# A change to a kernel

A Trainium2 kernel in Tile. Each change is traced through the code before it is run; then its result is given, and at the end why.

## The inputs

From the reference program:

~~~python
D_MODEL = 1024
BATCH = 1
SEQ = 1024
DEPTH = 1
GRID_W = 64
CTX_LEN = 256
HEAD_DIM = 64
N_Q_HEADS = 8
N_KV_HEADS = 2
GROUP = N_Q_HEADS // N_KV_HEADS
WINDOW = 128
BLOCK = 128
ROPE_THETA = 10000.0
N_FOURIER_GROUPS = 4
FOURIER_GROUP_CH = 128
FOURIER_W = N_FOURIER_GROUPS * FOURIER_GROUP_CH
Q_W = N_Q_HEADS * HEAD_DIM
KV_W = N_KV_HEADS * HEAD_DIM
IN_W = Q_W + 2 * KV_W + FOURIER_W + 2 * D_MODEL
D_FF = 2816
CONV_WIDTH = 3
EPS = 1e-6
NEG = -1e30
kernel_name = "hybrid_swa_fnet_convffn_dit_block"
_drawn_inputs = setup_inputs
def setup_inputs(seed: int = 0) -> dict:
    key = jax.random.key(seed)
    ks = jax.random.split(key, 19)
    f32 = jnp.float32
    D = D_MODEL
    def nrm(k, shape, s):
        return jax.random.normal(k, shape, f32) * s
    return {
        'x': nrm(ks[0], (BATCH, SEQ, D), 1.0),
        'c': nrm(ks[1], (BATCH, D), 1.0),
        'ctx': nrm(ks[2], (BATCH, CTX_LEN, D), 1.0),
        'c_ctx': nrm(ks[3], (D,), 1.0),
        'w_mod': nrm(ks[4], (DEPTH, D, 6 * D), 0.5 * D ** -0.5),
        'b_mod': nrm(ks[5], (DEPTH, 6 * D), 0.01),
        'g_pre1': 1.0 + nrm(ks[6], (DEPTH, D), 0.05),
        'g_post1': 1.0 + nrm(ks[7], (DEPTH, D), 0.05),
        'g_pre2': 1.0 + nrm(ks[8], (DEPTH, D), 0.05),
        'g_post2': 1.0 + nrm(ks[9], (DEPTH, D), 0.05),
        'w_in': nrm(ks[10], (DEPTH, D, IN_W), D ** -0.5),
        'sink': nrm(ks[11], (DEPTH, N_Q_HEADS), 0.5),
        'w_pa': nrm(ks[12], (DEPTH, Q_W, D), Q_W ** -0.5),
        'w_pf': nrm(ks[13], (DEPTH, FOURIER_W, D), FOURIER_W ** -0.5),
        'w_out': nrm(ks[14], (DEPTH, D, D), D ** -0.5),
        'w_up': nrm(ks[15], (DEPTH, D, 2 * D_FF), D ** -0.5),
        'conv_w': nrm(ks[16], (DEPTH, CONV_WIDTH, D_FF), CONV_WIDTH ** -0.5),
        'conv_b': nrm(ks[17], (DEPTH, D_FF), 0.01),
        'w_down': nrm(ks[18], (DEPTH, D_FF, D), D_FF ** -0.5),
    }
def setup_inputs(seed=0):
    import zlib
    import numpy as np
    out = dict(_drawn_inputs(seed))
    spreads = {}
    factors = {'b_mod': 3.678,
     'g_pre1': 3.364,
     'g_post1': 3.702,
     'g_pre2': 2.998,
     'g_post2': 3.798,
     'sink': 64.0,
     'conv_b': 28.297}
    for name, (base, spread) in spreads.items():
        noise = np.random.default_rng([zlib.crc32(name.encode()), seed]).standard_normal(out[name].shape)
        drawn = base * np.exp(spread * noise) if base else spread * noise
        out[name] = __import__('jax').numpy.asarray(drawn.astype(out[name].dtype))
    for name, factor in factors.items():
        out[name] = (out[name] * factor).astype(out[name].dtype)
    return out
~~~

## The kernel

This version passes the check below. Parts that the changes do not touch are left out, as marked.

~~~python
import math
from contextlib import ExitStack
import numpy as np
import concourse.bass as bass
import concourse.tile as tile
from concourse import mybir
from concourse._compat import with_exitstack
F = mybir.dt.float32
R = mybir.dt.float32r
AF = mybir.ActivationFunctionType
ALU = mybir.AluOpType
AX = mybir.AxisListType
P = 128
D = 1024
S = 1024
L = 256
NT = S // P
KT = D // P
NH, NKV, HD, GRP = 8, 2, 64, 4
FF = 2816
NF = FF // P
EPS = 1e-6
# ... lines 23 to 27 left out
def fbits(ap):
    return ap.bitcast(F)
@with_exitstack
def block_kernel(ctx: ExitStack, tc: tile.TileContext, t: dict, out: bass.AP, dbg: dict):
    nc = tc.nc
    PSUM = bass.MemoryType.PSUM
    def pool(name, bufs=1, side=None, space=None):
# ... lines 35 to 39 left out
        return tc.alloc_tile_pool(name=name, bufs=bufs, reuse_waits="tile", **kw) if space != bass.MemoryType.DRAM else tc.alloc_tile_pool(name=name, bufs=bufs, space=space)
# ... lines 41 to 43 left out
    def dscr(name, shape, dtype=F):
        return dram.tile(shape, dtype, tag=name, name=name)
    def s(name, dtype=F):
        return spool.tile([P, 512], dtype, tag="s", name=name, bufs=40)
    load = nc.sync.dma_start
    store = nc.sync.dma_start
    copy = nc.scalar.copy
    def tt(out, a, b, op, eng=None):
        return (eng or nc.vector).tensor_tensor(out=out, in0=a, in1=b, op=op)
    def add(out, a, b, eng=None):
        return tt(out, a, b, ALU.add, eng)
    def sub(out, a, b, eng=None):
        return tt(out, a, b, ALU.subtract, eng)
    def mul(out, a, b, eng=None):
        return tt(out, a, b, ALU.mult, eng)
# ... lines 59 to 67 left out
    load(out=ident, in_=t["ident"])
# ... lines 69 to 85 left out
    def tiny(name, n, bufs=4, dtype=F):
        return small.tile([P, n], dtype, tag=f"ty{n}", name=name, bufs=bufs)
    def rstd_of(parts, name, fill=None):
# ... lines 89 to 91 left out
        sq = tiny(f"sq{name}", 1, 16)
# ... lines 93 to 96 left out
        nc.vector.reciprocal(out=r, in_=sq)
        n1 = tiny(f"n1{name}", 1, 16)
# ... lines 99 to 103 left out
    def rstd_steps(parts, name):
        v, sq, r, n1, r2 = (tiny(f"{n}{name}", 1, 16) for n in ("v", "sq", "r", "n1", "r2"))
        def one():
            add(v, parts[:, 0:1], parts[:, 1:2])
            nc.vector.tensor_scalar(out=v, in0=v, scalar1=1.0 / D, scalar2=EPS, op0=ALU.mult, op1=ALU.add)
            nc.scalar.activation(out=sq, in_=v, func=AF.Sqrt)
        def two():
            nc.vector.reciprocal(out=r, in_=sq)
            nc.vector.scalar_tensor_tensor(out=n1, in0=r, scalar=v, in1=r, op0=ALU.mult, op1=ALU.mult)
            nc.vector.tensor_scalar(out=n1, in0=n1, scalar1=-0.5, scalar2=1.5, op0=ALU.mult, op1=ALU.add)
            mul(r2, r, n1)
        return one, two, r2
    def transpose8(xn, psf, name):
        res = []
        for kh in range(2):
# ... lines 119 to 124 left out
    OPS = ("B11", "B21", "T2", "T1", "T3", "T4n", "B22")
    def hb_tiles(hp, ops, n, ta="ha", tb="hb"):
        res = {}
# ... lines 128 to 132 left out
    def hb_puts(hb, o, srcs, eng=None):
# ... lines 134 to 136 left out
    def hb_part(hb, o, cs, k0, k1, eng=None):
# ... lines 138 to 146 left out
    STA = {"P1": "A11", "P2": "A12", "P3": "S4", "P4": "A22", "P5": "S1", "P6": "S2", "P7": "S3"}
# ... lines 148 to 157 left out
    def wino(pairs, items, psf, hooks, slots=False, seng=None):
        st = [dict() for _ in pairs]
        seng = seng or [nc.gpsimd]
        def ready(j):
            return isinstance(pairs[j][0], dict)
        def do_fetch(j, p):
            ld, _, nm, _, nk = pairs[j]
# ... lines 165 to 177 left out
        def do_load(j, keys=("A11", "A21", "A12", "A22")):
            ld, _, nm, _, nk = pairs[j]
# ... lines 180 to 199 left out
        def do_conv(j, p, eng=None):
# ... lines 201 to 242 left out
        due = {}
        def at_item(k, *fns):
            due.setdefault(k, []).extend(fns)
        def flush(k):
            fns = due.pop(k, [])
            for fn in fns:
                for n, f in fn() or ():
                    if n:
                        at_item(k + n, f)
                    else:
                        fns.append(f)
# ... lines 254 to 341 left out
        if slots:
            return run2, ahead, flush, due, do_load, do_conv, do_add, mm, evac2, st
        return run, lead, main, do_load, do_conv, do_add, mm, evac, after, st
    psA = pool("psA", 1, space=PSUM)
    def ps(name):
        return psA.tile([P, 512], F, tag="ps", name=name, bufs=8)
    for r0 in range(0, VROWS, P):
        nr = min(P, VROWS - r0)
        vt = s(f"vt{r0}")
        load(out=vt[:nr, :P], in_=t["vecs"][r0:r0 + nr, :])
        pv = ps(f"pv{r0}")
        nc.tensor.transpose(pv[:, :nr], vt[:nr, :P], ident[:nr, :nr])
        copy(vec[:, r0:r0 + nr], pv[:, :nr])
    nc.scalar.activation(out=sv, in_=vec[:, VC:VC + 16], func=AF.Sigmoid)
    nc.scalar.activation(out=small.tile([P, 1], F, name="warm"), in_=sv[:, 0:1], func=AF.Sqrt, scale=0.0)
    mul(sv, sv, vec[:, VC:VC + 16])
    hbp = pool("hb1", 1, side="right")
    hb = hb_tiles(hbp, ("B11", "T1"), 4, "ga", "gb")
# ... lines 360 to 368 left out
    def wm_load(k, c0):
        wm = misc.tile([P, 512], F, tag="wm", name=f"wm{c0}_{k}", bufs=6)
        load(out=wm, in_=w_mod[k * P:(k + 1) * P, c0:c0 + 512])
# ... lines 372 to 374 left out
    def x_load(tk):
        xs[tk] = [s(f"x{tk}{i}") for i in range(2)]
        for i in range(2):
            load(out=xs[tk][i], in_=x_in[tk * P:(tk + 1) * P, i * 512:(i + 1) * 512])
    def wm_quarter(a, q, k):
        load(out=a.rearrange("p (w c) -> p w c", w=2),
             in_=w_mod[k * P:(k + 1) * P, :2 * D].rearrange("p (w c) -> p w c", w=2)[:, :, q * 256:(q + 1) * 256])
    def wm_stage(q):
        for k in range(KT):
            i = q % 2 * 8 + k
            if i == 15:
                a = misc.tile([P, 512], F, tag="wm", name=f"wm{q}", bufs=6)
            else:
                if i % 3 == 0:
                    st_.append(hbp.tile([P, 3, 512], F, tag="ha", name=f"ws{q}{i}", bufs=10))
# ... lines 390 to 393 left out
    def x_square(tk):
        if tk % 2 == 0:
            xss[tk] = tiny(f"ss{tk}", 4, 16)
# ... lines 397 to 400 left out
    def x_norm(tk, fill=()):
        fill = list(fill)
        def between():
            if fill:
                fill.pop(0)()
        ss, nm = xss[tk], f"x{tk}"
        v, sq, r, n1 = (tiny(f"{n}{nm}", 2, 8) for n in ("v", "sq", "r", "n1"))
        add(v, ss[:, 0:4:2], ss[:, 1:4:2])
        nc.vector.tensor_scalar(out=v, in0=v, scalar1=1.0 / D, scalar2=EPS, op0=ALU.mult, op1=ALU.add)
        nc.scalar.activation(out=sq, in_=v, func=AF.Sqrt)
        between()
        nc.vector.reciprocal(out=r, in_=sq)
        mul(n1, r, r)
        mul(n1, n1, v)
        between()
        nc.vector.tensor_scalar(out=n1, in0=n1, scalar1=-0.5, scalar2=1.5, op0=ALU.mult, op1=ALU.add)
        mul(r, r, n1)
# ... lines 418 to 421 left out
    def x_scale(tk, h, eng):
        if eng is None:
            nc.scalar.activation(out=xs[tk][h], in_=xs[tk][h], func=AF.Identity, scale=xr_[tk])
        else:
            eng.tensor_scalar(out=xs[tk][h], in0=xs[tk][h], scalar1=xr_[tk], scalar2=1.0, op0=ALU.mult, op1=ALU.mult)
    def affine(out, src, kh, eng, ks):
        for k in ks:
            a, b = ax[:, 0, kh * 4 + k:kh * 4 + k + 1], sx[:, 0, kh * 4 + k:kh * 4 + k + 1]
            o, i = out[:, k * P:(k + 1) * P], src[:, k * P:(k + 1) * P]
            if eng is None:
                nc.scalar.activation(out=o, in_=i, func=AF.Identity, scale=a, bias=b)
            else:
                eng.tensor_scalar(out=o, in0=i, scalar1=a, scalar2=b, op0=ALU.mult, op1=ALU.add)
# ... lines 435 to 437 left out
    def x_raw(tk):
        hraw[tk, 1] = s(f"hr{tk}1")
        copy(hraw[tk, 1], pt[tk][1])
    def x_first(tk, ks=range(4), kh=0, eng=None):
        if ks[0] == 0:
            hraw[tk, kh] = s(f"hr{tk}{kh}")
        affine(hraw[tk, kh], pt[tk][kh], kh, eng, ks)
    def x_second(tk, ks, eng):
        affine(hraw[tk, 1], hraw[tk, 1], 1, eng, ks)
# ... lines 447 to 464 left out
    def mod_vec(q):
        k0, ks = 2 * q, slice(2 * q, 2 * q + 2)
        for c in range(2):
            add(sx[:, c, ks], modp[q][:, c:4:2], vec[:, VSH1 + k0:VSH1 + k0 + 2])
            add(ax[:, c, ks], modp[q][:, 4 + c:8:2], vec[:, VSC1 + k0:VSC1 + k0 + 2])
            nc.vector.scalar_tensor_tensor(out=ax[:, c, ks], in0=ax[:, c, ks], scalar=1.0, in1=vec[:, VG1 + k0:VG1 + k0 + 2],
                                           op0=ALU.add, op1=ALU.mult)
    w_in = t["w_in"]
    ropet = [[misc.tile([P, 512], F, tag=f"rope{i}{h}", name=f"rope{i}{h}") for h in range(2)] for i in range(2)]
    def rope_load():
        for i in range(2):
            for h in range(2):
                load(out=ropet[i][h], in_=t["rope"][i, :, h * 512:(h + 1) * 512])
    SWAP = [(i + 16) % 32 for i in range(32)]
    def w_quads(w, c1, c2):
        def ld(key, q):
            c, kh = (c1, c2)[int(key[1]) - 1], int(key[2]) - 1
            load(out=q.rearrange("p (k c) -> p k c", k=4),
                 in_=w[kh * 512:(kh + 1) * 512, c:c + P].rearrange("(k p) c -> p k c", p=P))
        return ld
    def raw_evac(post, name):
        def ev(q, pst, sn):
            d = s(f"c{q}_{name}")
            if sn is None:
                copy(d, pst)
            else:
                add(d, pst, sn)
            return lambda: post(q // 10 - 1, q % 10 - 1, d)
        return ev
    def rope_split(src, h, name, dst, r):
        sh = s(f"sh{name}")
        nc.vector.stream_shuffle(sh, src, SWAP)
        mul(sh, sh, ropet[1][h], nc.gpsimd)
        mul(src, src, ropet[0][h])
        add(src, src, sh, nc.gpsimd)
        def done():
            hi, lo = s(f"rh{name}", R), s(f"rl{name}", R)
            split(hi, lo, src)
            for d, part in zip(dst, (hi, lo)):
                store(out=d[r:r + P, h * 512:(h + 1) * 512], in_=fbits(part))
        return done
    def post_kv(m, h, d):
        if m == 0:
            return rope_split(d, h, f"k{h}", (kh_d, kl_d), 0)
        store(out=v_d[:, h * 512:(h + 1) * 512], in_=d)
# ... lines 510 to 513 left out
    def post_g(j):
        def post(m, h, d):
            nc.scalar.activation(out=d, in_=d, func=AF.Sigmoid)
            return lambda: store(out=(sga_d, sgf_d)[m][j * P:(j + 1) * P, h * 512:(h + 1) * 512], in_=d) and None
# ... lines 518 to 529 left out
    for j in range(6):
        pairs.append(g_pair(j))
        if j == 2:
            pairs.append(w_in_pair(K0, V0, post_kv, "kv"))
        if j in (2, 4):
            pairs.append(w_in_pair(Q0 + (j - 2) * P, Q0 + (j - 1) * P, post_q(j - 2), f"q{j - 2}"))
# ... lines 536 to 539 left out
    def at(k, *fns):
        hooks.setdefault(k, []).extend(fns)
    def gate_rows(i, h):
        def fetch():
            bt, gp = s(f"bt{i}{h}"), s(f"gp{i}{h}")
            load(out=bt, in_=t["rows"][2 * i:2 * i + 1, h * 512:(h + 1) * 512].to_broadcast([P, 512]))
            load(out=gp, in_=t["rows"][2 * i + 1:2 * i + 2, h * 512:(h + 1) * 512].to_broadcast([P, 512]))
            gtr[i, h] = bt, gp
        def done(rows):
# ... lines 549 to 552 left out
            mul(bt, bt, gp)
        def keep():
            store(out=gt_d[i, :, h * 512:(h + 1) * 512], in_=gtr[i, h][0])
        return fetch, done, keep
    gtr = {}
    def col_vec(w, h):
        def done(rows):
# ... lines 560 to 565 left out
            else:
                add(a2[:, ks], pc[:, :4], vec[:, VSC2 + h * 4:VSC2 + h * 4 + 4])
                nc.vector.scalar_tensor_tensor(out=a2[:, ks], in0=a2[:, ks], scalar=1.0, in1=vec[:, VG2 + h * 4:VG2 + h * 4 + 4],
                                               op0=ALU.add, op1=ALU.mult)
# ... lines 570 to 574 left out
    def ada_load(g, ks, spare=True):
        for k in ks:
            if k < 6 and spare:
                if k % 3 == 0:
                    st_.append(hbp.tile([P, 3, 512], F, tag="ha", name=f"wa{g}{k}", bufs=10))
                wmt[g, k] = st_[-1][:, k % 3, :]
                load(out=wmt[g, k], in_=w_mod[k * P:(k + 1) * P, groups[g][0]:groups[g][0] + 512])
# ... lines 582 to 589 left out
    def ada_copy(g):
        rows = s(f"ac{g}")
        copy(rows, rowp[g])
        rowp[g] = rows
    def ada_done(k, g):
        fetch, done, keep = groups[g][1]
        if fetch:
            at(k, fetch)
            at(k + 6, keep)
        at(k + 3, lambda: done(rowp[g]))
    for g in range(6):
        ada_done(17 + 2 * g, g)
    for g in (6, 7):
        k0 = 28 + (g - 6) * 10
        for k in range(KT):
            at(k0 + k, lambda g=g, k=k: ada_load(g, (k,), False))
        at(k0 + 8, lambda g=g: ada_rows(g, 0))
        at(k0 + 12, lambda g=g: (ada_rows(g, 1), ada_copy(g)))
        ada_done(k0 + 13, g)
    hcr, hc, cxt, wkv = {}, {}, {}, {}
    def ctx_load(i):
        cxt[i] = [s(f"cx{i}{h}") for h in range(2)]
        for h in range(2):
            load(out=cxt[i][h], in_=t["ctx"][i * P:(i + 1) * P, h * 512:(h + 1) * 512])
    def ctx_norm(i):
        xt = cxt[i]
        ss = tiny(f"css{i}", 2, 8)
# ... lines 617 to 622 left out
    def ctx_turn(i):
        for kh, pt in enumerate(transpose8(cxt[i], ps, f"c{i}")):
            for k in range(4):
                kk = kh * 4 + k
# ... lines 627 to 630 left out
                if kh == 0:
                    nc.scalar.activation(out=o, in_=pt[:, k * P:(k + 1) * P], func=AF.Identity, scale=a, bias=b)
                else:
                    nc.vector.tensor_scalar(out=o, in0=pt[:, k * P:(k + 1) * P], scalar1=a, scalar2=b, op0=ALU.mult, op1=ALU.add)
# ... lines 635 to 642 left out
    def fold_group(g):
# ... lines 644 to 649 left out
        sub(tu[:, g:g + 1], pt_[:, o:o + 1], pt_[:, o + 1:o + 2])
        sub(tu2[:, g:g + 1], pt_[:, o + 2:o + 3], pt_[:, o + 3:o + 4])
# ... lines 652 to 654 left out
        sub(fo[:, 1:], f0[:, 1:], f1[:, :0:-1])
# ... lines 656 to 658 left out
        for w, src in enumerate((fe, fo)):
            d = s(f"fd{g}{w}")
            for e, op in enumerate((add, sub) if w == 0 else (sub, add)):
# ... lines 662 to 666 left out
            fold[g].append(d)
    NI = len(items)
    where = {it: k for k, it in enumerate(items)}
    NP = len(pairs)
    for g in range(4):
        at(where[NP - 4 + g // 2, "P3"] + 2 + g % 2, lambda g=g: fold_group(g))
    kcs, vcT = [], []
    def ctx_kv():
# ... lines 675 to 682 left out
        kcs.append(s("kcs", R))
        split(kcs[0][:, :L], kcs[0][:, L:], pkv[0][:, :L])
        vcT.append(s("vcT"))
        copy(vcT[0][:, :L], pkv[1][:, :L])
    kx = where[NP - 5, "P1"] - 14
    for k, fn in ((0, lambda: ctx_load(0)), (3, lambda: ctx_load(1)), (8, lambda: ctx_norm(0)), (11, lambda: ctx_norm(1)),
                  (10, lambda: late_loads(1)), (14, lambda: ctx_turn(0)), (17, lambda: ctx_turn(1)), (18, lambda: late_loads(2)),
                  (20, ctx_split), (23, ctx_kv)):
        at(kx + k, fn)
    vT, dtr = [], {}
    def late_loads(i):
        if i == 0:
            c128.append(s("c128"))
            load(out=c128[0][:, :2 * P], in_=t["dftc"])
            alt.append(s("alt"))
            load(out=alt[0], in_=t["alt"].to_broadcast([P, 512]))
        elif i == 1:
            for j in range(4):
                wkv[j] = s(f"wkv{j}")
                load(out=wkv[j].rearrange("p (k c) -> p k c", k=2),
# ... lines 703 to 708 left out
        elif i == 3:
            for h in range(2):
                vT.append(s(f"vT{h}"))
                load(out=vT[h], in_=v_d[:, h * 512:(h + 1) * 512])
        else:
            for j in range(2):
                dtr[0, j] = s(f"dt0{j}")
                load(out=dtr[0, j], in_=t["dft"][0, j * P:(j + 1) * P, :])
    c128, alt = [], []
    at(NI - 14, lambda: late_loads(0))
    run, lead, main, pre, conv, sums, mm, evac, after, st = wino(pairs, items, ps, hooks, seng=[nc.vector])
    with tc.manual_schedule():
# ... lines 721 to 738 left out
        hb.update(hb_tiles(hbp, [o for o in OPS if o not in hb], 10))
# ... lines 740 to 769 left out
        hb_part(hb, "B11", {c: hraw[c, 0] for c in (0, 2, 1, 3)}, 0, 2)
        mod_rows(1, range(8))
        ada_load(0, range(KT))
        conv(0, "P1")
        mm(0, range(2))
        mod_copy(1)
        conv(1, "P1")
# ... lines 777 to 781 left out
        conv(2, "P1")
        hb_part(hb, "B11", {c: hraw[c, 0] for c in (0, 2, 1, 3)}, 2, 4)
# ... lines 784 to 799 left out
        hb_part(hb, "B21", b21, 0, 2)
        conv(0, "P2")
# ... lines 802 to 806 left out
        def turn(tk, kh):
            p_ = ps(f"ptx{tk}{kh}")
            for k in range(4):
                nc.tensor.transpose(p_[:, k * P:(k + 1) * P], xs[tk][kh][:, k * P:(k + 1) * P], ident)
            pt.setdefault(tk, {})[kh] = p_
        def t1(c, eng=None):
            sub(hraw[c, 0], hraw[c + 4, 0], hraw[c, 0], eng)
        for c in range(4):
            x_second(c, (2, 3), engs[c])
        hb_part(hb, "B21", b21, 2, 4)
# ... lines 817 to 820 left out
        conv(1, "P2")
# ... lines 822 to 825 left out
        conv(2, "P2")
# ... lines 827 to 842 left out
        hb_puts(hb, "T1", {c: hraw[c, 0] for c in range(4)})
# ... lines 844 to 877 left out
        for c in range(4):
            sub(hraw[c, 0], hraw[c + 4, 1], hraw[c, 0])
        hb_puts(hb, "T2", {c: hraw[c, 0] for c in range(4)})
# ... lines 881 to 892 left out
        for c in range(4):
            sub(hraw[c + 4, 0], hraw[c + 4, 1], hraw[c + 4, 0])
        mm(10)
        ada_rows(4, 1)
        hb_puts(hb, "T3", {c: hraw[c + 4, 0] for c in range(4)})
# ... lines 898 to 904 left out
        for c in range(4):
            sub(hraw[c, 0], hraw[c, 1], hraw[c, 0])
# ... lines 907 to 910 left out
        hb_puts(hb, "T4n", {c: hraw[c, 0] for c in range(4)})
        mm(13)
        mm(14)
        hb_puts(hb, "B22", {c: hraw[c + 4, 1] for c in range(4)})
# ... lines 915 to 923 left out
    with tc.manual_schedule():
# ... lines 925 to 944 left out
        def m2(name, dtype=F):
            return mid.tile([P, 512], dtype, tag="m", name=name, bufs=28)
        def mp(name, w, dtype=F):
            return mid.tile([P, 640], dtype, tag="p", name=name, bufs=12)[:, :w]
        def m4(name, dtype=F):
            return mid.tile([P, 1024], dtype, tag="l", name=name, bufs=6)
# ... lines 951 to 960 left out
        for kv in range(NKV):
            kt_ = m4(f"kst{kv}", R)
            load(out=fbits(kt_[0:64, :]), in_=kh_d[kv * 64:(kv + 1) * 64, :])
            load(out=fbits(kt_[64:128, :]), in_=kl_d[kv * 64:(kv + 1) * 64, :])
            kst.append(kt_)
        mask = miscA.tile([P, 1152], F, tag="mask", name="mask")
        load(out=mask, in_=t["mask"])
        snk = miscA.tile([P, NH], F, tag="snk", name="snk")
        load(out=snk, in_=t["sink"].to_broadcast([P, NH]))
# ... lines 970 to 973 left out
        for kv in range(NKV):
            load(out=fbits(kc[0:64, kv * L:(kv + 1) * L]), in_=fbits(kcs[0][kv * 64:(kv + 1) * 64, :L]))
            load(out=fbits(kc[64:128, kv * L:(kv + 1) * L]), in_=fbits(kcs[0][kv * 64:(kv + 1) * 64, L:]))
        for j in range(2):
            dtr[1, j] = s(f"dt1{j}")
            load(out=dtr[1, j], in_=t["dft"][1, j * P:(j + 1) * P, :])
# ... lines 980 to 989 left out
    def ps1(name, tag="ps", bufs=2):
        return psB.tile([P, 512], F, tag=tag, name=name, bufs=bufs)
    vst = {}
    def v_stack(i, src):
# ... lines 994 to 999 left out
        copy(hi[:, :, 0, :], pvv)
        sub(hi[:, :, 1, :], pvv, fbits(hi[:, :, 0, :]))
# ... lines 1002 to 1004 left out
    def dft_chan(g):
        chan[g] = []
        for w in range(2):
# ... lines 1008 to 1012 left out
            chan[g].append((hi, lo))
    pqs = {}
    def dft_pos(g, wide=False):
        if wide:
            pp = psB.tile([P, 1024], F, tag="ss", name=f"ppq{g}", bufs=2)
# ... lines 1018 to 1025 left out
    def dft_out(g):
# ... lines 1027 to 1029 left out
        for w, e in ((0, 0), (1, 1)):
            cs = slice(e * 256, e * 256 + 256)
            m = 4 + 4 * w + g
            nc.vector.scalar_tensor_tensor(out=tmp[:, cs], in0=alt[:, :256], scalar=tuo[:, m:m + 1], in1=pq[w][:, cs], op0=ALU.mult, op1=ALU.add)
        sub(o0[:, 0::2], tmp[:, :256], pq[1][:, :256])
        sub(o0[:, 1::2], pq[0][:, 256:], tmp[:, 256:])
# ... lines 1036 to 1042 left out
    def att_load(b, kv):
        nm = f"{b}{kv}"
        qs = []
        for i, src in enumerate((qh_d, ql_d)):
            q_ = miscA.tile([P, 512], R, tag="q", name=f"qs{nm}{i}", bufs=6)
            for half in range(2):
                load(out=fbits(q_[half * 64:half * 64 + 64, :]).rearrange("p (g q) -> p g q", g=GRP),
                     in_=src[kv * 256:(kv + 1) * 256, b * P:(b + 1) * P].rearrange("(g d) q -> d g q", d=HD))
            qs.append(q_)
        return qs
    class Unit:
        def __init__(self, b, kv):
            self.b, self.kv, self.nm = b, kv, f"{b}{kv}"
            self.k0, self.k1 = max(0, b - 1), min(NT, b + 2)
            self.nl = (self.k1 - self.k0) * P
            self.w = self.nl + L
            mo = P if b == 0 else 0
            self.mk = mask[:, 640:640 + self.w] if b == NT - 1 else mask[:, mo:mo + self.w]
            self.tiles = list(range(self.k0, self.k1)) + [8, 9]
            self.qs = att_load(b, kv)
            self.pt, self.parts = {}, {}
        def score(self, g):
            lo = 512 - self.nl
            if g == 0:
                self.mx = tiny(f"mx{self.nm}", 4, 16)
            ssc = psB.tile([P, 1024], F, tag="ss", name=f"ss{self.nm}{g}", bufs=2)
            for i in range(2):
                nc.tensor.matmul(ssc[:, lo:512], self.qs[i][:, g * P:(g + 1) * P], kst[self.kv][:, self.k0 * P:self.k1 * P], start=i == 0, stop=i == 1)
# ... lines 1071 to 1076 left out
        def guard(self):
            hs = slice(self.kv * GRP, self.kv * GRP + GRP)
            self.m = tiny(f"nm{self.nm}", 4, 16)
            nc.vector.scalar_tensor_tensor(out=self.m, in0=self.mx, scalar=-SCALE, in1=nsnk[:, hs], op0=ALU.mult, op1=ALU.min)
            self.es, self.sm = tiny(f"es{self.nm}", 4, 16), tiny(f"sm{self.nm}", 4, 16)
# ... lines 1082 to 1086 left out
        def norm(self):
            add(self.sm, self.sm, self.es)
            nc.vector.reciprocal(out=self.sm, in_=self.sm)
            for g in range(GRP):
                nc.gpsimd.tensor_scalar(out=self.pt[g], in0=self.pt[g], scalar1=self.sm[:, g:g + 1], scalar2=1.0, op0=ALU.mult, op1=ALU.mult)
# ... lines 1092 to 1105 left out
        def fold(self):
            tp = m2(f"tp{self.nm}")
            copy(tp[64:128, :], self.po[0:64, :])
# ... lines 1109 to 1114 left out
    def merge_raw(w, j, nm):
        raw = s(f"w{nm}{j}")
        load(out=raw.rearrange("p (k c) -> p k c", k=4), in_=w[:, j * P:(j + 1) * P].rearrange("(k p) c -> p k c", p=P))
        return raw
    def merge_w(w, j, nm, eng=nc.gpsimd, raw=None):
        if raw is None:
            raw = merge_raw(w, j, nm)
        hi, lo = s(f"wh{nm}{j}", R), s(f"wl{nm}{j}", R)
        split(hi, lo, raw, eng)
        return hi, lo
    pfw, pfs = {}, {}
    def pf_load(i):
        j, h = divmod(i, 2)
        if j < KT:
# ... lines 1129 to 1131 left out
            load(out=pfs[i], in_=sgf_d[j * P:(j + 1) * P, h * 512:(h + 1) * 512])
    def pf_weights(j):
        if j < KT:
            pfw[j] = merge_w(t["w_pf"], j, "pf", raw=pfw[j])
    pfp = {}
    def pf_tile(i, ks):
# ... lines 1138 to 1143 left out
        if ks[-1] == 3:
            mul(pfs[i], pfp[i], pfs[i])
            store(out=mf_d[j * P:(j + 1) * P, h * 512:(h + 1) * 512], in_=pfs[i])
# ... lines 1147 to 1152 left out
    def step(a, b, c, i, late):
        n = len(c.tiles)
        for g in range(6):
            if g == 3 and b:
                b.norm()
            if g < n:
                c.turn(g)
            if b and g < 3:
                b.exp(g + 1)
            if a and g < GRP:
                a.score(g)
            if g == (1 if i else 2):
                pf_tile(i, range(2))
            if 2 <= g and g - 2 < n:
                c.prod(g - 2)
            if g == 3 and a:
                a.guard()
            if g == 4:
                if a:
                    a.exp(0)
                pf_tile(i, range(2, 4))
                late()
        for j in range(4, n):
            c.prod(j)
        c.fold()
# ... lines 1178 to 1180 left out
    def pa_load(j, h, alloc):
        pal[j, h] = (alloc(f"sga{j}{h}"), alloc(f"mf{j}{h}"))
        for x, src in zip(pal[j, h], (sga_d, mf_d)):
            load(out=x, in_=src[j * P:(j + 1) * P, h * 512:(h + 1) * 512])
# ... lines 1185 to 1190 left out
    def pa_out(j, h):
        sg, mf = pal[j, h]
        mul(sg, pap[j, h], sg)
# ... lines 1194 to 1196 left out
        copy(msp[j, h][0], mf)
    def pa_low(j, h):
        sub(msp[j, h][1], pal[j, h][1], fbits(msp[j, h][0]))
    U = [(b, kv) for b in range(NT) for kv in range(NKV)]
# ... lines 1201 to 1247 left out
    def late(i):
        def do():
# ... lines 1250 to 1253 left out
            if NU - 4 <= i < NU:
                j = i - NU + 4
                paw[j] = merge_w(t["w_pa"], j, "pa", raw=paw[j])
# ... lines 1257 to 1259 left out
    with tc.manual_schedule():
        for i in range(NU):
# ... lines 1262 to 1269 left out
            step(unit(i + 2), unit(i + 1), unit(i), i, late(i))
    for i in range(EARLY):
        pa_mm(*PA[i], psB.tile([P, 1024], F, tag="ss", name=f"pa{i}", bufs=2)[:, :512])
# ... lines 1273 to 1282 left out
    def ps(name):
        return psC.tile([P, 512], F, tag="ps", name=name, bufs=8)
# ... lines 1285 to 1287 left out
    def so(name):
        return miscO.tile([P, 512], F, tag="so", name=name, bufs=11)
    ow = pool("ow", 1, side="right")
    def o2(name, tag, n):
        return ow.tile([P, 512], R, tag=tag, name=name, bufs=n)
    wo, w0s = {}, []
    def wo_load(k, h):
        raw = s(f"wor{k}{h}")
        load(out=raw, in_=t["w_out"][k * P:(k + 1) * P, h * 512:(h + 1) * 512])
        if h == 0:
            if k == 0:
                w0 = [hbl.tile([P, 3, 512], R, tag="ha", name=f"w0a{i}", bufs=4) for i in range(4)]
                w0 = [w0[i][:, j, :] for i in range(4) for j in range(3)]
                w0s.extend(w0 + [hbl.tile([P, 1, 512], R, tag="hb", name=f"w0b{i}", bufs=4)[:, 0, :] for i in range(4)])
# ... lines 1302 to 1304 left out
        copy(wo[k, h][0], raw)
        return lambda: sub(wo[k, h][1], raw, fbits(wo[k, h][0]))
    def merge(i):
# ... lines 1308 to 1312 left out
        if i - EARLY < KT:
            low.append(wo_load(i - EARLY, 0))
        if i % 2 == 0 and 4 <= i // 2 + 2 < KT:
            raw, m = merge_raw(t["w_pa"], i // 2 + 2, "pa"), i // 2 + 2
            paw[m] = s(f"whpa{m}", R), s(f"wlpa{m}", R)
            copy(paw[m][0], raw)
            low.append(lambda: sub(paw[m][1], raw, fbits(paw[m][0])))
# ... lines 1320 to 1326 left out
    ssy = small.tile([P, NT + 1, 4], F, tag="ssy", name="ssy")
    yp, ry, pt = {}, {}, {}
    for h in range(2):
        load(out=G1[h], in_=gt_d[0, :, h * 512:(h + 1) * 512])
# ... lines 1331 to 1338 left out
    def xr_load(tk):
        xr[tk] = [so(f"xr{tk}{i}") for i in range(2)]
        for i in range(2):
            load(out=xr[tk][i], in_=x_in[tk * P:(tk + 1) * P, i * 512:(i + 1) * 512])
    def x1_store(tk):
        for h in range(2):
            store(out=x1_d[tk * P:(tk + 1) * P, h * 512:(h + 1) * 512], in_=xr[tk][h])
    def y_norm(tk, n, fill=()):
        fill = list(fill)
        def between():
            if fill:
                fill.pop(0)()
        ss = ssy[:, tk, 2 * n[0]:2 * n[0] + 2 * len(n)]
        v, sq, r, n1 = (tiny(f"{q}y{tk}{n[0]}", 2, 8)[:, :len(n)] for q in ("v", "sq", "r", "n1"))
        add(v, ss[:, 0::2], ss[:, 1::2])
        nc.vector.tensor_scalar(out=v, in0=v, scalar1=1.0 / D, scalar2=EPS, op0=ALU.mult, op1=ALU.add)
        nc.scalar.activation(out=sq, in_=v, func=AF.Sqrt)
        between()
        nc.vector.reciprocal(out=r, in_=sq)
        mul(n1, r, r)
        mul(n1, n1, v)
        nc.vector.tensor_scalar(out=n1, in0=n1, scalar1=-0.5, scalar2=1.5, op0=ALU.mult, op1=ALU.add)
        mul(r, r, n1)
        for f in fill:
            f()
        for i, q in enumerate(n):
            ry[tk - q, q] = r[:, i:i + 1]
    def y_gate(tk, h):
        z = so(f"z{tk}{h}")
        zn[tk, h] = z
        nc.vector.scalar_tensor_tensor(out=z, in0=yp[tk, h], scalar=ry[tk, 0], in1=G1[h], op0=ALU.mult, op1=ALU.mult)
    def y_res(tk, h, eng):
        add(xr[tk][h], xr[tk][h], zn[tk, h], eng)
    def x_sq(tk, h):
        nc.scalar.activation(out=zn[tk, h], in_=xr[tk][h], func=AF.Square, accum_out=ssy[:, tk + 1, 2 + h:3 + h])
    def z_scale(tk, h, eng=None):
        if eng is None:
            nc.scalar.activation(out=zn[tk, h], in_=xr[tk][h], func=AF.Copy, scale=ry[tk, 1])
        else:
            eng.tensor_scalar(out=zn[tk, h], in0=xr[tk][h], scalar1=ry[tk, 1], scalar2=1.0, op0=ALU.mult, op1=ALU.mult)
    def y_turn(tk):
        pt[tk] = transpose8([zn[tk, h] for h in range(2)], ps, f"z{tk}")
        for kh in range(2):
            h2[tk, kh] = s(f"h2{tk}{kh}")
    def y_affine(tk, kks, eng):
        for kk in kks:
            kh, c = kk // 4, slice(kk % 4 * P, kk % 4 * P + P)
            o, i, a, b = h2[tk, kh][:, c], pt[tk][kh][:, c], a2[:, kk:kk + 1], s2[:, kk:kk + 1]
            if eng is None:
                nc.scalar.activation(out=o, in_=i, func=AF.Identity, scale=a, bias=b)
            else:
                eng.tensor_scalar(out=o, in0=i, scalar1=a, scalar2=b, op0=ALU.mult, op1=ALU.add)
    miscF, ubuf = [], []
    HF = NF // 2
# ... lines 1393 to 1399 stand in the diff
    def g_store(f, p, *parts):
        c, k = place[f % HF]
        for d, x in zip(g_d[c, p], parts):
            store(out=d[:, :, k * P:(k + 1) * P].rearrange("m p t -> p m t"), in_=x.rearrange("p (m t) -> p m t", t=P))
    def g_ready(f, p, src):
        hi, lo = s(f"gh{p}{f}", R), s(f"gl{p}{f}", R)
        copy(hi, src)
        return [(1, lambda: sub(lo, src, fbits(hi)) and None), (3, lambda: g_store(f, p, fbits(hi), fbits(lo)))]
    def g_sums(f):
        (a11, a21), (a12, a22) = kept[f - HF], kept[f]
# ... lines 1410 to 1416 stand in the diff
        gt = {}
        def finish():
            u = ubuf[i % 2]
            cw = [vec[:, VCW + w * NF + f:VCW + w * NF + f + 1] for w in range(3)]
            tb = miscF[0].tile([P, S], F, tag="tb", name=f"tb{f}", bufs=2)
            def scale():
                nc.scalar.activation(out=tb, in_=u[:, 1:1025], func=AF.Identity, scale=cw[1], bias=vec[:, VCB + f:VCB + f + 1])
            def conv():
                nc.vector.scalar_tensor_tensor(out=tb, in0=u[:, 0:1024], scalar=cw[0], in1=tb, op0=ALU.mult, op1=ALU.add)
                nc.vector.scalar_tensor_tensor(out=tb, in0=u[:, 2:1026], scalar=cw[2], in1=tb, op0=ALU.mult, op1=ALU.add)
            def silu():
                nc.scalar.activation(out=tb, in_=tb, func=AF.Silu)
            def gate():
                for h in range(2):
                    mul(gt[h], gt[h], tb[:, h * 512:(h + 1) * 512])
                kept[f] = gt[0], gt[1]
            if f < HF:
                rest = [(4, lambda: g_ready(f, "P1", gt[0]))]
            else:
                rest = [(4, lambda: g_ready(f, "P2", gt[0])), (4, lambda: g_ready(f, "P4", gt[1])), (5, lambda: g_sums(f))]
            scale()
            return [(1, conv), (2, silu), (3, gate)] + rest
        def ev(q, pst, sn):
            u = ubuf[i % 2]
            if q == 11:
                add(u[:, 1:513], pst, sn)
            elif q == 22:
                gt[1] = s(f"gg{f}")
                add(gt[1], pst, sn)
            elif q == 21:
                gt[0] = s(f"gf{f}")
                copy(gt[0], pst)
            else:
                add(u[:, 513:1025], pst, sn)
                return [(1, finish)]
# ... lines 1452 to 1466 stand in the diff
        for i in range(2):
            if slot < 7:
                hp, n = (hbl, 4) if slot < 2 else (hbp, 10)
                a = hp.tile([P, 3, 512], R, tag="ha", name=f"d{o}{c}{i}", bufs=n)
                parts.append([a[:, k, :] for k in range(3)])
            else:
                hp, n = (hbl, 4) if slot == 7 and i == 0 else (hbp, 10)
# ... lines 1474 to 1513 stand in the diff
    x1t = {}
    def y_tile(i, n):
        if len(yd) < 3:
            return s(f"yd{i}{n}")
        return miscD[0].tile([P, 512], F, tag="yd", name=f"yd{i}{n}", bufs=13)
# ... lines 1519 to 1525 stand in the diff
        store(out=out[i * P:(i + 1) * P, n * 512:(n + 1) * 512], in_=yd[i, n])
    def x1_load(i):
        for h in range(2):
            x1t[i, h] = s(f"xf{i}{h}")
            load(out=x1t[i, h], in_=x1_d[i * P:(i + 1) * P, h * 512:(h + 1) * 512])
    def down_pair(c, m):
        last = c == len(CH) - 1
        ld = {p: [d[m] for d in g_d[c, p]] for p in STA}
        half = set()
        def finish(i, n):
            first = i not in half
            half.add(i)
            if not first and m == NT // 2 - 1:
                return None
            def squares():
                d_square(i, n)
                d_gate(i, n)
                if first:
                    return None
                rs = rstd_steps(ssd[:, i, :], f"d{i}")
                return [(1, rs[0]), (2, lambda: [rs[1](), d_out(i, 0, rs[2]), d_out(i, 1, rs[2])] and None),
                        (4, lambda: [d_store(i, h) for h in range(2)] and None)]
            return [(1, squares)]
        def ev(q, pst, sn):
            i, n = m + NT // 2 * (q // 10 - 1), q % 10 - 1
            if c == 0:
                if pst is not None:
                    yd[i, n] = y_tile(i, n)
                    if sn is None:
                        copy(yd[i, n], pst)
                    else:
                        add(yd[i, n], pst, sn)
# ... lines 1558 to 1564 stand in the diff
                return None
            add(y, y, pst)
            return finish(i, n) if last else None
        return ev, ld
    hb, mov = {}, {}
    START = [(j, p) for p, n in (("P1", 3), ("P2", 2), ("P5", 3), ("P6", 3), ("P7", 3)) for j in range(n)] + [(0, "P4"), (0, "P3"), (1, "P4")]
    pairs = [(w_quads(t["w_up"], f * P, FF + f * P), up_pair(i, f), f"u{f}", mov, 4)
             for i, f in enumerate(f for r in range(HF) for f in (r, r + HF))]
    for c in range(len(CH)):
        for m in range(NT // 2):
            ev, ld = down_pair(c, m)
            pairs.append((ld, ev, f"d{c}{m}", dmov[c], CH[c][1]))
    items = wino_items(len(pairs), START)
    pos = {it: k for k, it in enumerate(items)}
# ... lines 1579 to 1584 stand in the diff
    def load_g2():
# ... lines 1586 to 1591 stand in the diff
    run, ahead, flush, due, pre, conv, sums, mm, evac, st = wino(pairs, items, ps, hooks, True, seng)
    with tc.manual_schedule():
        V = nc.vector
        def t1(c):
            sub(h2[c, 0], h2[c + 4, 0], h2[c, 0])
        def t2(c):
            sub(h2[c, 0], h2[c + 4, 1], h2[c, 0])
        def t3(c):
            sub(h2[c + 4, 0], h2[c + 4, 1], h2[c + 4, 0])
        def t4(c):
            sub(h2[c, 0], h2[c, 1], h2[c, 0])
        def y_token(tk):
            y_square(tk, 1)
            y_norm(tk, (0,))
            y_new(tk)
            y_norm(tk + 1, (1,))
            for h in range(2):
                z_scale(tk, h, V)
        def y_new(tk):
            for h in range(2):
                y_gate(tk, h)
                y_res(tk, h, V)
                x_sq(tk, h)
        for i in range(EARLY, len(PA)):
            merge(i)
        pa_out(*PA[-1])
        low = [wo_load(k, 1) for k in range(4)]
        for f in (lambda: pa_low(*PA[-1]), *low):
# ... lines 1620 to 1634 left out
        for tk in range(2, 6):
# ... lines 1636 to 1654 left out
            if 2 < tk:
                conv(tk - 3, "P1")
# ... lines 1657 to 1674 left out
        hb.update(hb_tiles(hbl, ("B11", "B21"), 4))
        hb_puts(hb, "B11", {c: h2[c, 0] for c in range(4)})
        hb_puts(hb, "B21", {c: h2[c, 1] for c in range(4)})
        y_mm(6, 1)
        y_square(6, 1)
        conv(2, "P1")
# ... lines 1681 to 1688 left out
        hb.update(hb_tiles(hbp, OPS[2:], 10))
# ... lines 1690 to 1693 left out
        y_norm(7, (0, 1), [lambda: conv(0, "P2")])
# ... lines 1695 to 1714 left out
        conv(1, "P2")
        hb_puts(hb, "T1", {0: h2[0, 0], 1: h2[1, 0]})
# ... lines 1717 to 1721 left out
        hb_puts(hb, "T1", {2: h2[2, 0], 3: h2[3, 0]})
# ... lines 1723 to 1727 left out
        miscF.append(pool("miscF", 1, side="left"))
        for i in range(2):
            u = miscF[0].tile([P, S + 2], F, tag=f"u{i}", name=f"u{i}")
            nc.gpsimd.memset(u[:, 0:1], 0.0)
            nc.gpsimd.memset(u[:, S + 1:S + 2], 0.0)
            ubuf.append(u)
# ... lines 1734 to 1745 left out
        hb_puts(hb, "T2", {c: h2[c, 0] for c in range(4)})
        mm(7)
        conv(1, "P6")
        conv(2, "P6")
        for c in range(4):
            t3(c)
        mm(8)
        mm(9)
        mm(10)
        evac(8)
        hb_puts(hb, "T3", {c: h2[c + 4, 0] for c in range(4)})
        for j in range(3):
            st[j].pop("hold", None)
            conv(j, "P7")
        evac(9)
        evac(10)
        for c in range(4):
            t4(c)
        ahead(10)
        mm(11)
        mm(12)
        mm(13)
        hb_puts(hb, "T4n", {c: h2[c, 0] for c in range(4)})
        hb_puts(hb, "B22", {c: h2[c + 4, 1] for c in range(4)})
        for k in range(11, 14):
            ahead(k)
            evac(k)
        seng[0] = nc.gpsimd
        M = len(items)
        run(14, M)
# ... lines 1776 to 1801 stand in the diff
    psC.release()
    small.release()
    spool.release()
    const.release()
    dram.release()
def _tables():
    f32 = np.float32
    half = HD // 2
    inv = (f32(10000.0) ** (-np.arange(0, half, 2, dtype=f32) / f32(half))).astype(f32)
    pos = np.arange(S)
    row = (pos // 64).astype(f32)
    col = (pos % 64).astype(f32)
    ar, ac = (row[:, None] * inv).astype(f32), (col[:, None] * inv).astype(f32)
    rope = np.zeros((2, P, S), f32)
    for p in range(P):
        d = p % HD
        ang = (ar if d < half else ac)[:, d % 16]
        rope[0, p] = np.cos(ang)
        rope[1, p] = np.sin(ang) * (-1.0 if d % 32 < 16 else 1.0)
    n = np.arange(256)
    k = np.concatenate([2 * n, 2 * n + 1])
    ph = 2 * np.pi * ((n[:, None] * k[None, :]) % S) / S
    dft = np.stack([np.cos(ph), np.sin(ph)]).astype(f32)
    dft[1, 0, :] = 0.0
    dft[1, :, 0] = 0.0
    c = np.arange(P)
    pc = 2 * np.pi * ((c[:, None] * c[None, :]) % P) / P
    sc = 1.0 / math.sqrt(S * P)
# ... lines 1830 to 1840 left out
def _arrays(a):
    b = a["b_mod"].reshape(6, D)
    vecs = np.concatenate([
        a["c"].reshape(8, P), a["c_ctx"].reshape(8, P), a["g_pre1"].reshape(8, P), a["g_pre2"].reshape(8, P),
        b[0].reshape(8, P), b[1].reshape(8, P), b[3].reshape(8, P), b[4].reshape(8, P),
        a["conv_b"].reshape(NF, P), a["conv_w"].reshape(3 * NF, P)], axis=0)
    rows = np.stack([b[2], a["g_post1"].reshape(D), b[5], a["g_post2"].reshape(D)])
    out = {
        "x": a["x"].reshape(S, D), "ctx": a["ctx"].reshape(L, D), "w_mod": a["w_mod"].reshape(D, 6 * D),
        "w_in": a["w_in"].reshape(D, -1), "sink": a["sink"].reshape(1, NH), "w_pa": a["w_pa"].reshape(512, D),
        "w_pf": a["w_pf"].reshape(512, D), "w_out": a["w_out"].reshape(D, D), "w_up": a["w_up"].reshape(D, 2 * FF),
        "w_down": a["w_down"].reshape(FF, D), "vecs": vecs, "rows": rows,
# ... lines 1853 to 1855 left out
def kernel(**inputs):
# ... lines 1857 to 1861 left out
    o = nc.dram_tensor("out_0", (S, D), F, kind="ExternalOutput").ap()
# ... lines 1863 to 1865 left out
    return r.results[0]["out_0"].reshape(1, S, D)
~~~

## The check

Each version is built for the chip and then run in the instruction-level simulator with its race detector on. The run must end, and the outputs must be finite and agree with the reference within bounds. A version can fail by a data race, a semaphore race, a deadlock, NaN or inf, wrong values, a read of memory that it has not written, or a refusal by the build. The simulator fills memory that was never written with NaN and refuses most reads of bytes that still belong to an earlier tile. Tile gives a tile its slot at its first write; tiles of one tag take their slots in the order in which the code first writes them, while other ready work may be reordered; a deadlock over slots is found when the kernel is built.

## Change 1, to the kernel above

~~~diff
--- before.py
+++ after.py
@@ -1393,7 +1393,7 @@
     CH = [(0, HF % 3)] + [(c, 3) for c in range(HF % 3, HF, 3)]
     place = {c0 + k: (c, k) for c, (c0, nk) in enumerate(CH) for k in range(nk)}
     def split_early(c, p):
-        return p in ("P1", "P2", "P4") or c == 0
+        return p in ("P1", "P2", "P4") or c in (0, len(CH) - 1)
     g_d = {(c, p): [dscr(f"g_d{c}{p}{i}", [NT // 2, P, nk * P]) for i in range(2 if split_early(c, p) else 1)]
            for c, (_, nk) in enumerate(CH) for p in STA}
     kept = {}
@@ -1410,7 +1410,7 @@
         s1 = s(f"gs{f}")
         early = split_early(place[f % HF][0], "P5")
         def step(p, op, d, a, b):
-            return lambda: (op(d, a, b, nc.gpsimd), [(2, lambda: g_ready(f, p, d)) if early else (2, lambda: g_store(f, p, d))])[1]
+            return lambda: (op(d, a, b, nc.gpsimd if f < NF - 2 else None), [(2, lambda: g_ready(f, p, d)) if early else (2, lambda: g_store(f, p, d))])[1]
         return [(0, step("P5", add, s1, a21, a22)), (0, step("P7", sub, a21, a11, a21)),
                 (1, step("P6", sub, a11, s1, a11)), (3, step("P3", sub, a12, a12, a11))]
     def up_pair(i, f):
@@ -1452,15 +1452,27 @@
         return ev
     w_down = t["w_down"]
     dmov = {c: {} for c in range(len(CH))}
-    def d_load(c, kh, n):
-        k0, nk = CH[c]
-        res = []
-        for k in range(nk):
-            raw = s(f"wd{c}{kh}{n}{k}")
-            r = (kh * HF + k0 + k) * P
-            load(out=raw, in_=w_down[r:r + P, n * 512:(n + 1) * 512])
-            res.append(raw)
-        return res
+    wt_d = {o: dscr(f"wt_d{o}", [HF * P, 512]) for o in ("T1", "T2", "T3", "T4n")}
+    PLACE = {"B11": (0, 0), "B12": (0, 1), "B21": (1, 0), "B22": (1, 1)}
+    def d_rows(o, r):
+        if o in wt_d:
+            return wt_d[o][r * P:(r + 1) * P, :]
+        kh, n = PLACE[o]
+        return w_down[(kh * HF + r) * P:(kh * HF + r + 1) * P, n * 512:(n + 1) * 512]
+    def d_diffs(r, i):
+        w = {}
+        def ld():
+            for o in ("B11", "B12", "B22", "B21"):
+                w[o] = miscF[0].tile([P, 512], F, tag="wt", name=f"w{o}{r}", bufs=4)
+                load(out=w[o], in_=d_rows(o, r))
+        def step(o, d, a, b):
+            sub(w[d], w[a], w[b])
+            w[o] = w[d]
+        at(i, ld)
+        for n, x in enumerate((("T1", "B11", "B12", "B11"), ("T3", "B12", "B22", "B12"), ("T2", "B22", "B22", "T1"),
+                               ("T4n", "B21", "B21", "T2"))):
+            at(i + 4 + n, lambda x=x: step(*x))
+            at(i + 6 + n, lambda o=x[0]: store(out=d_rows(o, r), in_=w[o]))
     def d_place(c, o):
         slot = (c * 7 + OPS.index(o)) % 9
         parts = []
@@ -1474,40 +1486,23 @@
                 parts.append([hp.tile([P, 1, 512], R, tag="hb", name=f"d{o}{c}{i}{k}", bufs=n)[:, 0, :] for k in range(3)])
         dmov[c][o] = parts
     def d_prep(c, jl):
-        raw, nk = {}, CH[c][1]
+        raw, (k0, nk) = {}, CH[c]
         i0 = pos[jl, "P1"]
-        def ld(n, kh, h):
-            raw[n] = d_load(c, kh, h)
-        def put(o, n, k):
+        def ld(o, k):
+            raw[o, k] = s(f"wd{o}{c}{k}")
+            load(out=raw[o, k], in_=d_rows(o, k0 + k))
+        def put(o, k):
             if k == 0:
                 d_place(c, o)
-            copy(dmov[c][o][0][k], raw[n][k])
-        def put_low(o, n, k):
-            sub(dmov[c][o][1][k], raw[n][k], fbits(dmov[c][o][0][k]))
-        def diff(d, a, b, k, eng=None):
-            if d not in raw:
-                raw[d] = [s(f"d{d}{c}{i}") for i in range(nk)]
-            sub(raw[d][k], raw[a][k], raw[b][k], eng)
-        def split_at(i, o, n, k):
-            at(i, lambda: put(o, n, k))
-            at(i + 1, lambda: put_low(o, n, k))
-        first = c == 0
-        for i, a in zip((-4, -2, -1, 0, 2) if first else (-10, -8, -7, -5, 1),
-                        (("11", 0, 0), ("21", 1, 0), ("12", 0, 1), ("22", 1, 1), ("21b", 1, 0))):
-            at(i0 + i, lambda a=a: ld(*a))
-        for k in range(nk):
-            split_at(i0 + (1 if first else -4) + k, "B11", "11", k)
-            split_at(i0 + (3 if first else -1) + k, "B21", "21", k)
-            e = 2 if first else 0
-            at(i0 + e + k, lambda k=k: diff("11", "12", "11", k, nc.gpsimd))
-            at(i0 + e + 1 + k, lambda k=k: diff("T2", "22", "11", k))
-            at(i0 + e + 2 + k, lambda k=k: diff("12", "22", "12", k, nc.gpsimd))
-            split_at(i0 + (5 if first else 2) + k, "T2", "T2", k)
-            split_at(i0 + (7, 5)[not first] + k, "T1", "11", k)
-            at(i0 + 6 + k, lambda k=k: diff("T2", "21b", "T2", k, nc.gpsimd))
-            split_at(i0 + (9, 8)[not first] + k, "T3", "12", k)
-            split_at(i0 + 11 + k, "T4n", "T2", k)
-            split_at(i0 + 13 + k, "B22", "22", k)
+            copy(dmov[c][o][0][k], raw[o, k])
+        def put_low(o, k):
+            sub(dmov[c][o][1][k], raw[o, k], fbits(dmov[c][o][0][k]))
+        for n, o in enumerate(OPS):
+            for k in range(nk):
+                i = i0 + (1 + 2 * n if c == 0 else 3 * n - 6 if n < 2 else 3 * n - 5) + k
+                at(i - 7, lambda o=o, k=k: ld(o, k))
+                at(i, lambda o=o, k=k: put(o, k))
+                at(i + 1, lambda o=o, k=k: put_low(o, k))
     miscD, yd = [], {}
     G2 = []
     ssd = small.tile([P, NT, 2], F, tag="ssd", name="ssd")
@@ -1519,7 +1514,7 @@
     def d_square(i, n):
         nc.scalar.activation(out=s(f"jd{i}{n}"), in_=yd[i, n], func=AF.Square, accum_out=ssd[:, i, n:n + 1])
     def d_gate(i, n):
-        mul(yd[i, n], yd[i, n], G2[n], nc.gpsimd)
+        mul(yd[i, n], yd[i, n], G2[n])
     def d_out(i, n, r, y=None):
         nc.vector.scalar_tensor_tensor(out=yd[i, n], in0=yd[i, n] if y is None else y, scalar=r, in1=x1t[i, n], op0=ALU.mult, op1=ALU.add)
     def d_store(i, n):
@@ -1558,7 +1553,7 @@
                 return None
             y = yd[i, n]
             if pst is None:
-                add(y, y, sn, nc.gpsimd)
+                add(y, y, sn)
                 if last and q == 11:
                     x1_load(m)
                     x1_load(m + NT // 2)
@@ -1579,6 +1574,8 @@
     hooks = {}
     for c in range(len(CH)):
         d_prep(c, NF + 4 * c - 1)
+    for r in range(HF):
+        d_diffs(r, pos[2 * r + 1, "P1"] + 2)
     def swap_misc():
         miscF[0].release()
         miscD.append(pool("miscD", 1, side="left"))
@@ -1586,6 +1583,7 @@
         for h in range(2):
             G2.append(s(f"G2{h}"))
             load(out=G2[h], in_=gt_d[1, :, h * 512:(h + 1) * 512])
+    at(pos[NF - 3, "P1"], lambda: seng.__setitem__(0, nc.vector))
     at(pos[NF - 1, "P3"] + 6, swap_misc)
     at(pos[NF + 12, "P1"], load_g2)
     seng = [nc.vector]
@@ -1776,26 +1774,26 @@
         i0, i1 = NT // 2 - 1, NT - 1
         d_square(i1, 0)
         d_gate(i1, 0)
+        rs1 = rstd_steps(ssd[:, i1, :], f"d{i1}")
+        rs1[0]()
+        rs1[1]()
         flush(M)
         for k in (1, 2):
             flush(M + k)
         assert not due, sorted(due)
         d_square(i0, 1)
-        y01 = s("y01")
-        mul(y01, yd[i0, 1], G2[1], nc.gpsimd)
-        v, sq, r, n1 = (tiny(f"{n}dl", 2, 8) for n in ("v", "sq", "r", "n1"))
-        add(v, ssd[:, i0::NT // 2, 0], ssd[:, i0::NT // 2, 1])
-        nc.vector.tensor_scalar(out=v, in0=v, scalar1=1.0 / D, scalar2=EPS, op0=ALU.mult, op1=ALU.add)
-        nc.scalar.activation(out=sq, in_=v, func=AF.Sqrt)
-        nc.vector.reciprocal(out=r, in_=sq)
-        mul(n1, r, r)
-        mul(n1, n1, v)
-        nc.vector.tensor_scalar(out=n1, in0=n1, scalar1=-0.5, scalar2=1.5, op0=ALU.mult, op1=ALU.add)
-        mul(r, r, n1)
-        for i, n in ((i1, 1), (i1, 0), (i0, 0), (i0, 1)):
-            w = i // (NT // 2)
-            d_out(i, n, r[:, w:w + 1], y01 if (i, n) == (i0, 1) else None)
-            d_store(i, n)
+        d_out(i1, 1, rs1[2])
+        d_store(i1, 1)
+        rs0 = rstd_steps(ssd[:, i0, :], f"d{i0}")
+        rs0[0]()
+        d_gate(i0, 1)
+        rs0[1]()
+        d_out(i0, 0, rs0[2])
+        d_store(i0, 0)
+        d_out(i0, 1, rs0[2])
+        d_store(i0, 1)
+        d_out(i1, 0, rs1[2])
+        d_store(i1, 0)
     miscD[0].release()
     hbl.release()
     hbp.release()
~~~

### Trace

1. The hunks in order.
- `split_early` now also covers chunk 3. Its `g_d` tiles come in hi/lo pairs.
- `g_sums` moves its sums to VectorE for f ≥ 20.
- `d_load` goes. New are DRAM scratch `wt_d` (four tiles of [1408, 512]), `d_rows`, and `d_diffs` with tag "wt" in `miscF`, 4 slots.
- `d_prep` loads each operand singly (tag "s") and no longer forms differences.
- `d_gate` and the `pst is None` add move to VectorE.
- Hooks are added for `d_diffs` with r = 0..10, and one that sets `seng[0]` to VectorE.
- The tail computes two separate rstds.

2. Chunk constants. HF = 11, so `CH` = (0,2), (2,3), (5,3), (8,3). The last index is 3, rows 8..10. `g_ready(f, p, d)` stores two parts through `zip(g_d[c, p], parts)`, and `ld` passes lists of length 2, the form chunk 0 already uses. With nk = 3 the P1, P2 and P4 lists already have that form. In `g_sums`, s1 is not rewritten after P5. P6 writes a11, which P3 only reads. P7 writes a21, which nothing rewrites. So the later `sub(lo, src, fbits(hi))` sees whole data.

3. Algebra of `d_diffs`. T1 puts B12−B11 into B11's tile. T3 puts B22−B12 into B12's tile. T2 puts B22−T1 into B22's tile. T4n puts B21−T2 into B21's tile. The removed code gave 12−11, 22−12, 22−(12−11) and 21−T2, so the values agree. B22 itself is later read from `w_down`, not from the overwritten tile. Operands are fp32 SBUF on VectorE. Each row's `w` is its own closure, and `o` and `x` are bound by default arguments.

4. Can T2 overwrite B22 before T3 has read it? T3 runs at i+5 and T2 at i+6, on one engine and one tile, a dependency the framework tracks. T1's tile is stored from i+6 and not overwritten afterwards. Closed.

5. Space. `miscF` held two tb of 4096 B and two u of 4104 B, about 16.4 KiB. Four wt of 2048 B make about 24.4 KiB. `miscD`, which replaces it on the same side, has 13 × 2048 B = 26 KiB. The peak there is not raised by this pool.

6. Is `miscF` released before the last wt use? Row 10 has i = pos[21,"P1"]+2, and its last store is at i+9, pos[21,"P1"]+11. `swap_misc` runs at pos[21,"P3"]+6. With P3 last of seven products that is P1+12 or later. At least one item separates them, in the right order.

7. Mover slots in `d_place`. For c = 1, T2 has slot 9%9 = 0, held by chunk 0's B11, whose last use is P1 of pair 25 at i0. The new put is at i0+1. T1 goes to slot 1 at i0+4, T3 to 2 at +7, T4n to 3 at +10, B22 to 4 at +13. Chunk 0's last P2, P6, P5 and P7 uses precede these in a seven-product pair. B11 and B21 of c = 1 use slots 7 and 8, not used by chunk 0. For c = 2, B11 and B21 use 5 and 6, last used in pair 25, while i0 is pos[29,"P1"]. For c = 0 the puts at +1, +3, +5, +7, +9, +11 and +13 equal the old ones. Closed.

8. Tag "s". A raw lives from i−7 to i+1, at about one new tile per item, so roughly nine are alive. Before, four or five groups of up to three were alive. The pressure does not clearly rise.

9. The tail. `rs1[0]` reads both columns of `ssd[:, i1, :]` before `flush(M)`. Column 0 is written just above. Is column 1 written? It comes from `squares`, due one item after (i1,1) finishes. The (i1,0) result is the one treated by hand, so (i1,1), q = 22, finishes first. `up_pair` also gets q = 12 last. If 22 ends with P7, ahead of P4 and P3, its square is due by M−2 and run inside the loop. `i0` column 1 is squared before `rs0[0]`, and `d_gate(i0, 1)` precedes `d_out(i0, 1)`. This place closes on that order.

10. Who writes `wt_d` before `d_prep` reads it? For chunk 1, rows 2..4 are hooked at pairs 5, 7 and 9, and read near pair 25. Row 10 is hooked at pair 21 and read near pair 33. Middle and last trips are in order.

11. The first trip, r = 0: i = pos[1,"P1"]+2. `items = wino_items(len(pairs), START)`, and `START` begins with P1 for j = 0, 1, 2. Its first 14 entries are P1×3, P2×2, P5×3, P6×3 and P7×3. The manual code agrees: `mm(11)`, `mm(12)`, `mm(13)` come after the "T3" puts and `conv(j, "P7")`. So pos[1,"P1"] = 1 and i = 3. The load is hooked at 3, the differences at 7, 8, 9 and 10, the stores at 9, 10, 11 and 12.

12. Are hooks 3 to 12 run? The loop is `run(14, M)`, and items 0..13 are issued by hand with `mm`, `conv`, `evac` and `ahead`. No printed line there calls a hook below 14. In the old code every hook sat at pos[21,"P1"]−10 or later, so none was needed. The loop body and lines 1734 to 1745 are left out. On the printed lines all nine hooks of row 0 are skipped. `assert not due` looks at `due`, not at `hooks`.

13. Consequence. Row 1 has i = pos[3,"P1"]+2, past `START`, so it and the rest run, and each `wt_d` tile is written in part. Chunk 0 is (0, 2), and its `ld(o, 0)` reads `wt_d[o][0:128, :]` for T2, T1, T3 and T4n. Those bytes were never written, so the load reads the simulator's NaN.

14. Return values: the store lambda returns an instruction. Existing hooks return tuples such as `(ada_rows(g, 1), ada_copy(g))`, so the first phase's hook caller does not unpack results. The second phase's caller is left out.

15. Weighing. The algebra, mover slots, pool exchange and tail close. The row-0 hooks below item 14 are the one place with no printed caller; if the left-out lines do not serve them, NaN from unwritten scratch is certain on every schedule. The forecast is NaN, with real doubt kept for the unprinted lines.

Verdict before the run: it produces NaN or inf (chance of passing: 40 in 100).

### Result

The version produced NaN or inf.

~~~text
NonfiniteError: wt_dT2_5861 has 65536 nan elements, 100%
~~~

## Trying a fix

Steps 12 and 13 found it. The 65536 elements of `wt_dT2_5861` are one 128 × 512 block; T2 is the first `wt_d` operand that chunk 0 loads. A repair must put row 0's hooks at 14 or later, without overlapping row 1 in the four "wt" slots.

~~~diff
--- before.py
+++ after.py
@@ -1576,5 +1576,5 @@
         d_prep(c, NF + 4 * c - 1)
     for r in range(HF):
-        d_diffs(r, pos[2 * r + 1, "P1"] + 2)
+        d_diffs(r, max(14 + 9 * r, pos[2 * r + 1, "P1"] + 2))
     def swap_misc():
         miscF[0].release()
~~~

Row 0 now loads at 14 and stores its last block at 23, within `run(14, M)`. The `9 * r` term keeps row 1 at 23 or later, and hooks of one item keep their insertion order, so the four slots are reused only after row 0's last store is issued. No pool grows. The doubt left is the left-out hook caller, and the tail's early `rs1[0]`, which the NaN may have hidden. A pass is likely. Chance of passing: 77 in 100.

The patched version read memory that it had not written, or went out of bounds.

~~~text
RuntimeError: Attempt to read data for sbuf tensor ssd_5864 (id: 1102) accessed memory that's uninitialized
~~~

### A second try, on top of the first

The first fault is gone: the NaN report for `wt_dT2_5861` does not return, and a fault it hid now shows in `ssd_5864`. In the tail, `rs1[0]()` adds columns 0 and 1 of `ssd[:, i1, :]`. Column 0 comes from `d_square(i1, 0)` just above. Column 1 comes from `squares` of (i1, 1), which `finish` returns as `(1, squares)`; likely it is still in `due` when the loop ends, and is run only by the flushes. Change 1 set the read before `flush(M)`, whereas the removed code read `ssd` after all three flushes. Step 9 wrongly took that square as run inside the loop. A repair must read after the last deferred square; `assert not due` proves that point. `rs0` already stands behind it and behind `d_square(i0, 1)`.

~~~diff
--- before.py
+++ after.py
@@ -1776,10 +1776,10 @@
         d_gate(i1, 0)
         rs1 = rstd_steps(ssd[:, i1, :], f"d{i1}")
-        rs1[0]()
-        rs1[1]()
         flush(M)
         for k in (1, 2):
             flush(M + k)
         assert not due, sorted(due)
+        rs1[0]()
+        rs1[1]()
         d_square(i0, 1)
         d_out(i1, 1, rs1[2])
~~~

After `assert not due` every deferred square has been issued, so both columns of `ssd[:, i1, :]` are written before `rs1[0]()` reads them, and `rs1[2]` is still ready before its first use in `d_out(i1, 1, rs1[2])`. The two chains hold ten tiny tiles against 16 slots, and no new tile is made. A wrong value elsewhere could still be hidden, but the run reached `ssd` without NaN from the movers. A pass is likely. Chance of passing: 88 in 100.

The patched version passed the check.

The run confirms both moves together; the patched version was not run on a chip. It cures the faults and keeps the change, save that the rstd of i1, which needs both columns, no longer starts ahead of the flushes. Waiting for all three flushes may be more order than that one square needs. That the square was still in `due` was a guess at left-out lines, marked "likely". The `9 * r` spacing was not tested alone.

## Why change 1 failed

Hooks run for item indices from 14: that is read from `run(14, M)`, as the loop body is left out. Before the change there was no `wt_d`, and the differences were formed from `w_down` in hooks near pairs 21, 25, 29 and 33.

A chip would be harmed too: row 0's writes to `wt_d` are absent from the program, and the movers would take whatever the scratch held.

The second rule: work that `finish` defers counts as issued only once its entry in `due` has been flushed. The old tail was protected because it added the columns of `ssd` after `assert not due`.

The trace in hindsight. Steps 11 to 13 decided the first fault. Step 12 rested on left-out lines and said so; the runs bear it out.

Step 9 is false where it closes. Its condition "If 22 ends with P7" led to a square "run inside the loop", but the first try's run stopped on an unwritten read of `ssd`, and the patched version passes once `rs1[0]()` stands behind the flushes. On the printed lines that square is known to be issued only behind the flushes, where the removed code read `ssd`. Step 15 repeats the error where it lists the tail among the places that close.

Step 5 is false at "about 16.4 KiB" and "about 24.4 KiB": 2 × 4096 + 2 × 4104 = 16,400 B, or 16.0 KiB, and with 4 × 2048 more it is 24,592 B, or 24.0 KiB. It changes nothing. Steps 6 and 7 lean on the unprinted item order of `wino_items`.

To carry over. When a change adds work to an index-keyed hook table, compute the smallest index and compare it with where the loop that calls the hooks starts, since an assertion on `due` does not notice entries left in `hooks`. When it moves a read ahead of a flush, find which deferred writes that flush still holds.
